# A change to a kernel

A Trainium2 kernel in raw Bass. Each change is traced through the code before it is run; then its result is given, and at the end why.

## The inputs

From the reference program:

~~~python
D_MODEL = 1024
BATCH = 1
SEQ = 512
DEPTH = 2
MEM_LEN = 256
N_EVEN = (DEPTH + 1) // 2
N_ODD = DEPTH // 2
MIX_WIDTH = D_MODEL
EPS = 1e-6
Q_BLOCK = 128
HGRN_DIM = 128
HGRN_WIDTH = MIX_WIDTH // 2
HGRN_HEADS = HGRN_WIDTH // HGRN_DIM
HGRN_CHUNK = 64
DIFF_WIDTH = MIX_WIDTH - HGRN_WIDTH
DIFF_HEADS = 4
DIFF_V_DIM = DIFF_WIDTH // DIFF_HEADS
DIFF_QK_DIM = DIFF_V_DIM // 2
FOX_WIDTH = MIX_WIDTH // 2
FOX_HEADS = 8
FOX_DIM = FOX_WIDTH // FOX_HEADS
CONV_CH = MIX_WIDTH - FOX_WIDTH
CONV_WIDTH = 31
XATTN_HEADS = 4
XATTN_DIM = D_MODEL // XATTN_HEADS
D_FF = 2816
EVEN_IN = 4 * HGRN_WIDTH + 3 * DIFF_WIDTH
EVEN_SPLITS = [HGRN_WIDTH, 2 * HGRN_WIDTH, 3 * HGRN_WIDTH, 4 * HGRN_WIDTH,
               4 * HGRN_WIDTH + DIFF_WIDTH, 4 * HGRN_WIDTH + 2 * DIFF_WIDTH]
ODD_IN = 3 * FOX_WIDTH + FOX_HEADS + 2 * CONV_CH
ODD_SPLITS = [FOX_WIDTH, 2 * FOX_WIDTH, 3 * FOX_WIDTH, 3 * FOX_WIDTH + FOX_HEADS,
              3 * FOX_WIDTH + FOX_HEADS + CONV_CH]
~~~

The reference program's inputs, by name, type and shape:

~~~text
x: float32 [1, 512, 1024]
mem: float32 [1, 256, 1024]
ffn_norm_pre: float32 [2, 2, 1024]
ffn_norm_post: float32 [2, 2, 1024]
ffn_w_gate: float32 [2, 2, 1024, 2816]
ffn_w_up: float32 [2, 2, 1024, 2816]
ffn_w_down: float32 [2, 2, 2816, 1024]
mix_norm_pre: float32 [2, 1024]
mix_norm_post: float32 [2, 1024]
even_w_in: float32 [1, 1024, 3584]
even_w_out: float32 [1, 1024, 1024]
hgrn_lb_logits: float32 [1, 512]
hgrn_norm_g: float32 [1, 512]
diff_lambda: float32 [1, 4, 64]
diff_norm_g: float32 [1, 512]
odd_w_in: float32 [1, 1024, 2568]
odd_w_out: float32 [1, 1024, 1024]
fox_f_bias: float32 [1, 8]
conv_w: float32 [1, 31, 512]
conv_b: float32 [1, 512]
conv_ln_g: float32 [1, 512]
conv_ln_b: float32 [1, 512]
xattn_norm_pre: float32 [2, 1024]
xattn_norm_post: float32 [2, 1024]
mem_norm_g: float32 [2, 1024]
xattn_w_q: float32 [2, 1024, 1024]
xattn_w_kv: float32 [2, 1024, 2048]
xattn_w_o: float32 [2, 1024, 1024]
~~~

## The kernel

This version passes the check below. Parts that the changes do not touch are left out, as marked.

~~~python
import math
from collections import Counter
import numpy as np
import concourse.bass as bass
from concourse import mybir
D = 1024
SEQ = 512
MEM = 256
FF = 2816
DEPTH = 2
assert (DEPTH + 1) // 2 == 1
P = 128
KT = D // P
TT = SEQ // P
# ... lines 15 to 20 left out
SPLIT_SLOTS = 4
LOOKAHEAD = 3
# ... lines 23 to 25 left out
CONV_W = 31
CONV_T = 4
# ... lines 28 to 30 left out
MEM_G, HGRN_G, DIFF_G, CONV_B, LN_G, LN_B, CONV_TAPS = 64, 80, 84, 88, 92, 96, 100
N_VEC = CONV_TAPS + CONV_W * CONV_T
def stages():
# ... lines 34 to 38 left out
    for l in range(DEPTH):
# ... lines 40 to 43 left out
        out.append(("mix_out", l, "late_kv" if late else None, 2, 4))
        out.append(("xq", l, None, 2, 4))
        out.append(("xo", l, None, 2, 4))
# ... lines 47 to 53 stand in the diff
CROSS_SLOT = [0, 2, 1, 3]
O_BANK = [6, 7, 4, 5]
def build(nc, A, out):
    f32, f32r, bf16, i8 = mybir.dt.float32, mybir.dt.float32r, mybir.dt.bfloat16, mybir.dt.int8
    ALU, ACT, AX = mybir.AluOpType, mybir.ActivationFunctionType, mybir.AxisListType
    MUL, ADD, SUB = ALU.mult, ALU.add, ALU.subtract
# ... lines 60 to 62 left out
    def place(name, shape, dt=f32, at=None, size=FLOAT):
        n = (int(np.prod(shape[1:])) * size + 31) // 32 * 32
        if at is None:
# ... lines 66 to 69 left out
    NB = 4 * SEQ
# ... lines 71 to 86 left out
    rsb = place("rsb", [P, SEQ])
# ... lines 88 to 101 left out
    rowsum = place("rowsum", [P, 2, 2])
    recip = place("recip", [P, 2, 2])
# ... lines 104 to 142 left out
    U0 = CONV_W - 1
    UN = CONV_T * (U0 + SEQ)
    u = place("u", [P, CONV_T, U0 + SEQ], f32, at(0))
    sg = place("sg", [P, CONV_T, SEQ], f32, at(UN))
    conv = place("conv", [P, CONV_T, SEQ], f32, at(UN + NB))
    c_q = place("c_q", [P, 4, SEQ], f32, at(UN + 2 * NB))
    c_k = place("c_k", [P, 4, SEQ], f32, at(UN + 3 * NB))
    c_v = place("c_v", [P, TT, SEQ], f32, at(UN + 4 * NB))
# ... lines 151 to 153 left out
    fox_probs = (place("fox_probs", [P, 2, 2, SEQ], f32, at(UN + 5 * NB + 1024)),
# ... lines 155 to 165 left out
    def sem(name):
        return nc.alloc_semaphore(name)
    x_loaded = [sem("first_half_loaded"), sem("second_half_loaded")]
    mem_loaded, rows_loaded, rest_loaded, small_loaded, stored = map(sem, (
        "mem_loaded", "rows_loaded", "rest_loaded", "small_loaded", "stored"))
    raw_full = [sem(f"raw_full{i}") for i in range(RAW_SLOTS)]
    hi_made, lo_made, pieces_used = map(sem, ("hi_made", "lo_made", "pieces_used"))
    bank_free = [sem("even_banks_free"), sem("odd_banks_free")]
    vector_step, scalar_step, pool_step = map(sem, ("vector_step", "scalar_step", "pool_step"))
    consts_ready, tables_ready, vec_ready, rest_ready, mem_squared, mem_scaled, memT_ready, lam_exp = map(sem, (
        "consts_ready", "tables_ready", "vec_ready", "rest_ready", "mem_squared", "mem_scaled", "memT_ready", "lam_exp"))
    transposed, x_transposed, post_gain_loaded, post_gain_used = map(sem, (
        "transposed", "x_transposed", "post_gain_loaded", "post_gain_used"))
    h_ready, xhi_ready, xlo_ready, m_hi_ready, m_lo_ready = map(sem, (
        "h_ready", "xhi_ready", "xlo_ready", "m_hi_ready", "m_lo_ready"))
    h_squared, ring_squared, ring_summed = map(sem, ("h_squared", "ring_squared", "ring_summed"))
    var_ready, rstd_ready, rstd_in_split, mean_ready, spread_ready, spread_used = map(sem, (
        "var_ready", "rstd_ready", "rstd_in_split", "mean_ready", "spread_ready", "spread_used"))
    gate_scaled, up_scaled, gate_silu, product_ready, mid_hi_ready, mid_lo_ready = map(sem, (
        "gate_scaled", "up_scaled", "gate_silu", "product_ready", "mid_hi_ready", "mid_lo_ready"))
    tile_done, y_ready, y_squared, proj_ready, v_ready, y_mixed = map(sem, (
        "tile_done", "y_ready", "y_squared", "proj_ready", "v_ready", "y_mixed"))
    scores_ready, negmax_ready, exp_done, probs_ready = map(sem, (
# ... lines 189 to 195 stand in the diff
        "decay_ready", "cross_ready", "cross_scores", "cross_copied", "cum_ready", "cum_hi_ready", "cum_lo_ready"))
    sigmoid_ready, conv_ready, conv_added, conv_summed, conv_centred, conv_scaled = map(sem, (
        "sigmoid_ready", "conv_ready", "conv_added", "conv_summed", "conv_centred", "conv_scaled"))
    y_silu, cv_scaled = sem("y_silu"), sem("cv_scaled")
    STAGES = stages()
    SQUARES_AT = [5, 9, 13]
    SPREAD_AT = [1, 2, 3, 4, 6, 10, 14]
    SCALED_AT = [n + 2 for n in SPREAD_AT]
    HI_AT = [n + 1 for n in SCALED_AT[:4]]
# ... lines 205 to 211 stand in the diff
    def straight(kind, ng):
        return A_GROUPS if kind == "even_in" else ng
    def group_pieces(kind, g, n, arg=None):
        return 1 if kind == "odd_in" and ODD_COLS[g][0] == "c_f" else \
# ... lines 216 to 219 left out
    def column_name(kind, g):
        return {"even_in": EVEN_COLS, "odd_in": ODD_COLS}[kind][g][0] if kind in ("even_in", "odd_in") else ""
    def from_h(kind, arg):
        return kind in ("even_in", "odd_in", "xq") or (kind == "gate_up" and arg[1] == 0)
# ... lines 224 to 227 left out
        return kind in ("mix_out", "xo") or (kind == "down" and arg[1] == 1)
# ... lines 229 to 241 left out
    for kind, l, arg, ng, n in STAGES:
# ... lines 243 to 252 left out
    class Engine:
# ... lines 254 to 257 left out
        def run(self, ins, s=None, n=1):
            s = self.chain if s is None else s
            self.made[s.name] += n
            ins.then_inc(s, n)
            self.last = (s, self.made[s.name])
        def own(self):
            self.eng.wait_ge(*self.last)
        def await_(self, s, n=1):
            self.seen[s.name] += n
            self.eng.wait_ge(s, self.seen[s.name])
        def release_banks(self):
            self.eng.wait_ge(*self.last).then_inc(bank_free[self.group % 2], 1)
        def group_done(self):
            self.eng.wait_ge(pieces_used, self.piece + SPLIT_SLOTS)
# ... lines 272 to 278 left out
    def _(sp):
# ... lines 280 to 282 left out
        def load_rest():
# ... lines 284 to 291 left out
            sp.dma_start(lam_in[:], A["diff_lambda"].broadcast_to([P, 4, 64])).then_inc(small_loaded, 16)
            with nc.allow_non_contiguous_dma("eight biases, one to a partition"):
                sp.dma_start(fbias[:, 0:1], A["fox_f_bias"].rearrange("o h -> h o")).then_inc(small_loaded, 16)
        def load(base, g, halves):
            slot = base % RAW_SLOTS
            if not isinstance(base, int) or base >= RAW_SLOTS or not isinstance(g, int) or g:
                sp.wait_ge(lo_made, base + 1 + 4 * g)
# ... lines 299 to 325 left out
        piece = ended = 0
        for kind, l, arg, ng, np_ in STAGES:
# ... lines 328 to 371 left out
            if ends_sublayer(kind, arg):
                sp.wait_ge(pieces_used, first_piece + 1 + SPLIT_SLOTS)
                if ended:
                    sp.wait_ge(post_gain_used, ended)
                sp.dma_start(post_gain[:], post_gain_rows(kind, l, arg).broadcast_to([P, D])).then_inc(post_gain_loaded, 16)
# ... lines 377 to 384 left out
    def _(pool):
        E = Engine(pool, pool_step)
# ... lines 387 to 429 left out
        for kind, l, arg, ng, np_ in STAGES:
# ... lines 431 to 436 left out
            if kind == "gate_up":
                def multiply(n):
                    pool.wait_ge(gate_silu, n)
                    pool.wait_ge(up_scaled, n)
                    g.tensor_tensor(up[:], gate[:], up[:], MUL).then_inc(product_ready, 1)
# ... lines 442 to 471 left out
    def _(act):
        E = Engine(act, scalar_step)
        a = nc.scalar.activation
        def split(n):
            slot = n % RAW_SLOTS
            act.wait_ge(raw_full[slot], 32 * (n // RAW_SLOTS + 1))
            act.wait_ge(pieces_used, n + 1)
            gains = piece_gain[n]
            if gains is None:
                a(flat(whi[:, slot]), flat(raw[:, slot]), ACT.Copy).then_inc(hi_made, 1)
                return
            hi, full = piece_rows(whi, slot, len(gains)), piece_rows(raw, slot, len(gains))
            for k, c in enumerate(gains):
                last = a(hi[:, k, :], full[:, k, :], ACT.Copy, scale=vec[:, c:c + 1])
            last.then_inc(hi_made, 1)
# ... lines 487 to 506 left out
        def square_tile(kind, bank, t, done):
            if t == TT - 1:
                act.wait_ge(pieces_used, done)
# ... lines 510 to 512 left out
        def close_sublayer(kind, n, n_stage):
            first, second = 4 * (E.group % 2), 4 * ((E.group + 1) % 2)
            done = E.piece + SPLIT_SLOTS
            split_next()
            if kind != "down":
                act.wait_ge(pieces_used, done)
# ... lines 519 to 557 left out
        def input_hi(k, ready=None):
            if ready is not None:
                E.await_(ready)
            E.run(a(xhi[:, k, :], y[:, k, :], ACT.Copy), xhi_ready)
        softplus_last = [None]
        def softplus_step(n):
# ... lines 564 to 567 left out
            elif n == 1:
                E.run(a(soft[:], soft[:], ACT.Exp, scale=-1.0))
# ... lines 570 to 573 left out
        def memory_input(l, ks=range(KT)):
            for k in ks:
                E.run(a(m_hi[l % 2][:, k, :], memT[:, k, :], ACT.Copy,
                        scale=vec[:, MEM_G + l * KT + k:MEM_G + l * KT + k + 1]), m_hi_ready)
        def exponents_of(nk_of, probs):
            t0 = E.seen[probsT_ready.name]
            def exponents(i):
# ... lines 581 to 583 left out
                nk = nk_of(i)
                for m in range(2):
                    E.run(a(probs[:, i % 2, m, 0:nk], PS[:, 2 * (i % 2) + m, 0:nk], ACT.Exp,
# ... lines 587 to 604 stand in the diff
                    E.run(a(dst, src, ACT.Copy), o_copied)
                if 1 <= i <= n_steps:
                    E.await_(probsT_ready)
                    if i >= 2:
# ... lines 609 to 622 stand in the diff
            src = src.rearrange("l j (k p) -> (l j k) p", p=P) if len(src.shape) == 3 else \
                src.rearrange("l (k p) -> (l k) p", p=P)
            act.dma_start(rows[r:r + src.shape[0], 0, :], src).then_inc(rows_loaded, 16)
            r += src.shape[0]
        assert r == MEM_G
        for b in range(2):
# ... lines 629 to 632 left out
            split(b)
        split(2)
# ... lines 635 to 637 left out
        split(3)
# ... lines 639 to 652 left out
        for n_stage, (kind, l, arg, ng, np_) in enumerate(STAGES):
# ... lines 654 to 657 left out
            if kind == "gate_up":
                for g in range(ng):
# ... lines 660 to 668 left out
                    a(mid_hi[:, 2 * g:2 * g + 2, :], up[:], ACT.Copy).then_inc(mid_hi_ready, 1)
# ... lines 670 to 673 left out
            for g in range(straight(kind, ng)):
# ... lines 675 to 678 left out
                for kp in range(3 if arg == "late_kv" else 0, group_pieces(kind, g, np_, arg)):
# ... lines 680 to 683 left out
                    if column_name(kind, g) == "a_q":
                        softplus_step(kp)
                    if kind == "xq" and g == 1 and kp >= 2:
# ... lines 687 to 698 stand in the diff
                if kind == "down":
                    E.seen[y_ready.name] += TT
                elif name in TOKEN_MAJOR:
                    dst = {"a_i": a_v, "b_v": b_v, "c_v": c_v}[name]
                    E.group_done()
                    for t in range(TT):
                        if name == "c_v" and t % 2:
                            continue
                        E.run(a(dst[:, t, :], PS[:, bank + t, :], ACT.Copy, scale=rstd_in[:, t:t + 1]), v_ready)
                    if name == "c_v":
                        E.await_(cv_scaled, 2)
                    E.release_banks()
                else:
                    E.await_(proj_ready)
                    if name == "a_f":
                        E.run(a(a_k[:], a_b[:], ACT.Sigmoid, scale=-1.0))
                    elif name == "a_g":
                        E.run(a(a_g[:], a_g[:], ACT.Silu))
                    elif name == "d_g":
                        E.run(a(sg[:], sg[:], ACT.Sigmoid), sigmoid_ready)
                    elif name == "c_f":
                        E.run(a(c_z[:, 1, :], c_z[:, 0, :], ACT.Abs))
                        E.own()
                        E.run(a(c_z[:, 1, :], c_z[:, 1, :], ACT.Exp, scale=-1.0))
# ... lines 723 to 727 left out
            if kind == "even_in":
                base, done = E.piece, LOOKAHEAD
# ... lines 730 to 734 left out
                for n in range(len(LEVELS) + 1):
# ... lines 736 to 738 left out
                    done = split_to(done, b_pieces(n) + LOOKAHEAD)
# ... lines 740 to 745 left out
                done = split_to(done, 12 + LOOKAHEAD)
# ... lines 747 to 764 left out
                exponents = exponents_of(lambda i: (i % TT + 1) * P, even_probs[0])
                copy_cross(0)
                memory_input(l, range(0, 4))
                copy_cross(1)
                memory_input(l, range(4, KT))
                exponents(0)
                copy_o(0)
                copy_o(1)
                exponents(1)
                copy_o(2)
                copy_o(3)
                def meanwhile(i):
                    if i >= TT + 1 and (i - TT - 1) % TT == 0:
                        E.own()
                        square_into_ring(y[:, 4 + (i - TT - 1) // TT, :])
                    if i in HI_AT:
                        input_hi(HI_AT.index(i), y_mixed)
                attention(16, lambda i: i % TT + 1,
                          lambda i: (y[:, 4 + i // TT, i % TT * P:(i % TT + 1) * P], PS[:, 6, 0:P]),
                          exponents, even_probs[1], meanwhile, l, True)
                E.group_done()
                for k in range(len(HI_AT), KT):
                    input_hi(k, y_mixed)
            if kind == "odd_in":
# ... lines 789 to 799 stand in the diff
                    square_into_ring(conv[:, c, :])
                split_next()
                split_next()
                for c in range(CONV_T):
                    E.await_(conv_scaled)
                    E.run(a(conv[:, c, :], conv[:, c, :], ACT.Silu, scale=vec[:, LN_G + c:LN_G + c + 1],
                            bias=vec[:, LN_B + c:LN_B + c + 1]), y_silu)
                    E.own()
                    E.run(a(xhi[:, 4 + c, :], conv[:, c, :], ACT.Copy), xhi_ready)
                act.wait_ge(pieces_used, E.piece + 1 + SPLIT_SLOTS)
                copy_kv(l, KV_GROUPS - 1)
            if kind == "xq":
                attention(8, lambda i: 2 * MT,
                          lambda i: (y[:, 4 * (i // TT):4 * (i // TT) + 4, i % TT * P:(i % TT + 1) * P],
                                     PS[:, 6 + i % 2, :].rearrange("p (a j) -> p a j", j=P)),
                          exponents, x_probs[l % 2][1], lambda i: input_hi(i - TT - 2) if i >= TT + 2 else None, None, True)
                E.own()
                for k in range(4, KT):
                    input_hi(k)
    @block.vector
    def _(dve):
        E = Engine(dve, vector_step)
        v = nc.vector
        def split(n):
            slot = n % RAW_SLOTS
            dve.wait_ge(hi_made, n + 1)
            gains = piece_gain[n]
            if gains is None:
                v.tensor_tensor(flat(wlo[:, slot]), flat(raw[:, slot]), flat(whi[:, slot]).bitcast(f32),
                                SUB).then_inc(lo_made, 1)
                return
            lo, hi, full = [piece_rows(t, slot, len(gains)) for t in (wlo, whi, raw)]
            for k, c in enumerate(gains):
                last = v.scalar_tensor_tensor(out=lo[:, k, :], in0=full[:, k, :], scalar=vec[:, c:c + 1],
                                              in1=hi[:, k, :].bitcast(f32), op0=MUL, op1=SUB)
            last.then_inc(lo_made, 1)
# ... lines 836 to 845 left out
        def input_lo(k, src=None):
            E.await_(xhi_ready)
            E.run(v.tensor_tensor(xlo[:, k, :], y[:, k, :] if src is None else src, xhi[:, k, :].bitcast(f32), SUB),
                  xlo_ready)
# ... lines 850 to 869 left out
        def close_sublayer(kind, n, n_stage):
            first, second = 4 * (E.group % 2), 4 * ((E.group + 1) % 2)
            done = E.piece + SPLIT_SLOTS
# ... lines 873 to 890 left out
            def add_second(t):
                if kind != "down":
                    return
                if t == TT - 1:
                    dve.wait_ge(pieces_used, done + n)
# ... lines 896 to 908 left out
            def update(t, made, parts=1):
                dve.wait_ge(*made)
                E.await_(rstd_ready)
                for n_part in range(parts):
                    part = h[:, t, n_part * D // parts:(n_part + 1) * D // parts]
                    E.run(v.scalar_tensor_tensor(out=part, in0=y_rows[:, t, n_part * D // parts:(n_part + 1) * D // parts],
                                                 scalar=rstd[:, t:t + 1], in1=part, op0=MUL, op1=ADD), h_ready)
            if kind == "down":
                dve.wait_ge(pieces_used, done)
# ... lines 918 to 956 left out
            split(E.piece + LOOKAHEAD)
            open_lo(2, x_banks[2])
# ... lines 959 to 965 stand in the diff
                                      axis=AX.X, op=ALU.max, negate=True), negmax_ready)
# ... lines 967 to 973 stand in the diff
                    E.run(v.tensor_scalar(p1, p1, recip[:, j, 1:2], lam[:, 6:7], MUL, MUL))
                    E.own()
                    E.run(v.scalar_tensor_tensor(out=p0, in0=p0, scalar=recip[:, j, 0:1], in1=p1,
                                                 op0=MUL, op1=ADD), probs_ready)
                else:
# ... lines 979 to 996 stand in the diff
            E.run(v.tensor_copy(vec[:, 0:MEM_G], PS[:, 0, 0:MEM_G]), vec_ready)
            E.own()
        def copy_rest(bank):
            E.await_(transposed)
            E.run(v.tensor_copy(vec[:, MEM_G:N_VEC], PS[:, bank, 0:N_VEC - MEM_G]), rest_ready)
            E.own()
            E.run(v.tensor_scalar(vec[:, DIFF_G:DIFF_G + 4], vec[:, DIFF_G:DIFF_G + 4], 1.0 - LAM_INIT, None, MUL))
            E.own()
        def lambda_sums():
            dve.wait_ge(small_loaded, 32)
            E.run(v.tensor_tensor(lam_in[:, 0:4:2, :], lam_in[:, 0:4:2, :], lam_in[:, 1:4:2, :], MUL))
            E.own()
            E.run(v.tensor_reduce(out=lam[:, 0:2], in_=lam_in[:, 0:4:2, :], axis=AX.X, op=ADD), lam_exp)
        def memory_variance():
            E.await_(mem_squared, 3)
            E.run(v.tensor_scalar(var[:, 8:8 + MT], lam[:, 4:6], 1.0 / D, EPS, MUL, ADD), var_ready)
            E.run(v.tensor_tensor(lam[:, 7:8], lam[:, 3:4], lam[:, 2:3], SUB))
            E.own()
            E.run(v.tensor_scalar(lam[:, 6:7], lam[:, 7:8], -LAM_INIT, None, ADD))
        def memory_scale():
            E.seen[rstd_ready.name] += 1
            dve.wait_ge(rstd_ready, E.seen[rstd_ready.name])
            for t in range(MT):
                E.run(v.tensor_scalar(mem_in[:, t, :], mem_in[:, t, :], rstd[:, 8 + t:9 + t], None, MUL), mem_scaled)
# ... lines 1021 to 1039 left out
        def convolve(n):
            for _ in range(n):
                next(conv_left, None)
# ... lines 1043 to 1056 left out
        for n_stage, (kind, l, arg, ng, np_) in enumerate(STAGES):
# ... lines 1058 to 1060 left out
            if kind == "gate_up":
                for g in range(ng):
# ... lines 1063 to 1083 left out
                    rows_scale = rsb[:].unsqueeze(1).broadcast_to([P, 2, SEQ])
                    v.tensor_tensor(gate[:], PS[:, bank:bank + 2, :], rows_scale, MUL).then_inc(gate_scaled, 1)
                    if mids > 1:
                        dve.wait_ge(mid_lo_ready, mids - 1)
                    v.tensor_tensor(up[:], PS[:, bank + 2:bank + 4, :], rows_scale, MUL).then_inc(up_scaled, 1)
# ... lines 1089 to 1097 left out
            if kind == "odd_in":
                E.run(v.memset(u[:, :, 0:U0], 0.0))
            if kind == "even_in":
                E.await_(tables_ready)
                E.run(v.tensor_copy(head_sel[:], head_sel_f[:]))
                E.run(v.tensor_scalar(alibi[:], position[:], slope[:, 0:1], None, MUL))
                E.own()
            for g in range(straight(kind, ng)):
                bank = 4 * (E.group % 2)
                name = column_name(kind, g)
# ... lines 1108 to 1110 left out
                for kp in range(3 if arg == "late_kv" else 0, group_pieces(kind, g, np_, arg)):
# ... lines 1112 to 1115 left out
                    if stats and (g, kp) == (0, 1):
                        input_spread(other)
                    if kind == "xq" and g == 1 and kp == 2:
# ... lines 1119 to 1133 stand in the diff
                            E.run(v.scalar_tensor_tensor(out=logf[:], in0=a_b[:], scalar=0.0, in1=soft[:],
                                                         op0=ALU.min, op1=SUB))
                            logf_made = E.last
                        dve.wait_ge(*logf_made)
                        for t in range(TT):
                            tok = slice(t * P, (t + 1) * P)
                            E.run(v.tensor_tensor_scan(a_b[:, kp, tok], ones[:], logf[:, kp, tok], 0.0, MUL, ADD))
# ... lines 1141 to 1147 left out
                elif name == "c_v":
                    E.group_done()
                    for t in range(1, TT, 2):
                        E.run(v.tensor_scalar(c_v[:, t, :], PS[:, bank + t, :], rstd_in[:, t:t + 1], None, MUL),
# ... lines 1152 to 1154 left out
                elif name == "c_f":
                    E.group_done()
                    E.run(v.tensor_tensor(c_z[:, 0, :], PS[0:FOX_HEADS, bank, :], rsb[0:FOX_HEADS, :], MUL))
# ... lines 1158 to 1162 left out
                    E.own()
                    E.run(v.tensor_tensor_scan(c_z[:, 2, :], ones[0:FOX_HEADS, 0:1].broadcast_to([FOX_HEADS, SEQ]),
                                               c_z[:, 0, :], 0.0, MUL, ADD))
                    E.own()
                    E.run(v.tensor_scalar(c_z[:, 0, :], c_z[:, 2, :], -1.0, None, MUL), cum_ready)
                    E.await_(cum_hi_ready)
                    E.run(v.tensor_tensor(cum_lo[:], c_z[:, 0, :], cum_hi[:].bitcast(f32), SUB), cum_lo_ready)
                else:
                    E.group_done()
                    dst = {"a_f": a_b, "a_q": a_q, "a_g": a_g, "d_g": sg, "c_q": c_q, "c_k": c_k}.get(name)
# ... lines 1173 to 1188 stand in the diff
                E.run(v.memset(scoresT[:], 0.0))
                base, done = E.piece, LOOKAHEAD
                b_bank = 4 * (E.group % 2)
                level_bank = 4 - b_bank
                def split_to(done, n):
                    for p in range(done, n):
                        split(base + p)
                    return n
                def b_group(dst, bank, scale):
                    E.piece += 4
                    E.group_done()
                    E.run(v.scalar_tensor_tensor(out=dst[:], in0=PS[:, bank:bank + 4, :], scalar=scale,
                                                 in1=rsb[:].unsqueeze(1).broadcast_to([P, 4, SEQ]), op0=MUL, op1=MUL),
# ... lines 1202 to 1237 left out
                for n in range(n_levels + 1):
# ... lines 1239 to 1244 left out
                    done = split_to(done, b_pieces(n) + LOOKAHEAD)
# ... lines 1246 to 1263 left out
                done = split_to(done, 12 + LOOKAHEAD)
# ... lines 1265 to 1278 left out
                def meanwhile(i):
# ... lines 1280 to 1287 left out
                    if i in SCALED_AT:
                        scale_head(SCALED_AT.index(i), 5)
                    if i - 1 in HI_AT:
                        input_lo(HI_AT.index(i - 1))
                memory_lo(l, range(0, 4))
                attention(16, *softmax_of(lambda i: (i % TT + 1) * P, True, even_probs[0]), True, meanwhile, True)
                E.group_done()
                for k in range(len(HI_AT), 7):
                    input_lo(k)
# ... lines 1297 to 1299 left out
                E.seen[rstd_ready.name] += 5
                scale_head(7, other + 1)
# ... lines 1302 to 1311 stand in the diff
                E.await_(conv_summed)
                E.run(v.tensor_scalar(var[:, 0:TT], PS[:, other, 0:TT], 1.0 / (CONV_T * P), None, MUL), mean_ready)
                E.await_(spread_ready)
# ... lines 1315 to 1322 left out
                for c in range(CONV_T):
                    E.run(v.tensor_tensor(conv[:, c, :], conv[:, c, :], PS[:, other + 2, :], MUL), conv_scaled)
                dve.wait_ge(pieces_used, E.piece + 1 + SPLIT_SLOTS)
                for k in range(4, KT):
                    input_lo(k, conv[:, k - 4, :])
            if kind == "xq":
                attention(8, maximum, normalize, False, lambda i: input_lo(i - TT - 3) if i >= TT + 3 else None,
                          started=True)
                for k in range(2, KT):
                    input_lo(k)
    @block.tensor
    def _(pe):
        E = Engine(pe, None)
# ... lines 1336 to 1340 left out
        def kv_piece(l, base, i):
            g, kp = divmod(i, 2)
            weights(base + i)
            if kp == 0:
                if g == KV_GROUPS - 1 and l % 2:
                    pass
                elif g:
                    E.await_(kv_copied)
                else:
                    E.seen[m_lo_ready.name] += KT
                    pe.wait_ge(m_lo_ready, E.seen[m_lo_ready.name])
            slot = (base + i) % SPLIT_SLOTS
            wh, wl = [t[:, slot].rearrange("p a (b n) -> p (a b) n", n=256) for t in (whi, wlo)]
            for j in range(4):
                k = 4 * kp + j
                for c in range(2):
                    cols = slice(c * P, (c + 1) * P)
                    w_parts = (wh[:, j, cols], wl[:, j, cols]) if g < 4 else (wh[:, j, :], wl[:, j, :])
                    m_parts = (m_hi[l % 2][:, k, :], m_lo[l % 2][:, k, :]) if g < 4 else \
                        (m_hi[l % 2][:, k, cols], m_lo[l % 2][:, k, cols])
                    parts = w_parts + m_parts if g < 4 else m_parts + w_parts
                    last = three(PS[:, 7, c * 256:(c + 1) * 256], *parts, k == 0 and c == 0, k == KT - 1 and c == 1,
                                 skip_group_check=True)
            last.then_inc(pieces_used, 1)
# ... lines 1365 to 1405 left out
        def last_group(bank, n_kp, src_hi, src_lo, ready, opens):
            base, lead = E.piece, n_kp - SPLIT_SLOTS
# ... lines 1408 to 1411 left out
            for kp in range(lead):
                piece(kp, range(TT)).then_inc(pieces_used, 1)
# ... lines 1414 to 1421 left out
            for kp in range(lead, lead + 2):
                piece(kp, (2, 3)).then_inc(pieces_used, 1)
# ... lines 1424 to 1428 left out
            for kp in range(lead + 2, n_kp):
                piece(kp, (3,)).then_inc(pieces_used, 1)
            E.piece += n_kp
        def first_group(ended):
            base, bank, other = E.piece, 4 * (E.group % 2), 4 * ((E.group + 1) % 2)
# ... lines 1434 to 1456 left out
            for kp in range(whole):
                pe.wait_ge(xlo_ready, ready + 2 * TT)
                piece(kp, TOKENS[1], stop=kp == whole - 1).then_inc(pieces_used, 4 - kp if kp == whole - 1 else 1)
# ... lines 1460 to 1468 left out
        def scores_of(qk):
            e0 = E.seen[exp_done.name]
            def scores(i):
                if i >= 2:
                    pe.wait_ge(exp_done, e0 + 2 * (i - 1))
# ... lines 1474 to 1480 stand in the diff
            for i in range(n_steps):
                bl = blocks(i)
                E.await_(probs_ready, len({m for m, _ in bl}))
                if i >= 1:
                    pe.wait_ge(probsT_copied, c0 + i)
                for n, (m, kt) in enumerate(bl):
                    last = nc.tensor.transpose(blocks_of(4, 6)[:, n, :], probs[:, i % 2, m, kt * P:(kt + 1) * P],
                                               ident[:])
                E.run(last, probsT_ready)
                if i + 2 < n_steps:
# ... lines 1491 to 1505 stand in the diff
            E.seen[o_copied.name] = o0 + n_steps
            pe.wait_ge(exp_done, e0 + 2 * n_steps)
            pe.wait_ge(o_copied, o0 + n_steps)
        def weights(base, g=0):
            pe.wait_ge(lo_made, base + 1 + RAW_SLOTS + 4 * g)
        def feature_major(slot, kp, n_kp, bank, src_hi, src_lo, k_of, n=SEQ):
# ... lines 1512 to 1534 left out
        pe.wait_ge(consts_ready, 1).then_inc(pieces_used, SPLIT_SLOTS)
# ... lines 1536 to 1555 left out
        for n_stage, (kind, l, arg, ng, np_) in enumerate(STAGES):
# ... lines 1557 to 1564 left out
            if kind == "gate_up":
                def body(base, g, group, n):
                    bank = 4 * (group % 2)
                    for kp in range(4):
# ... lines 1569 to 1573 left out
                        feature_major(slot, kp, 4, bank, xhi, xlo, lambda a_, b_: 2 * a_ + b_).then_inc(pieces_used, 1)
# ... lines 1575 to 1599 left out
            for g in range(straight(kind, ng)):
                wait_banks(E.group)
                if kind == "mix_out" and g == 1:
                    pe.wait_ge(*((head_scaled, KT) if l % 2 == 0 else (conv_scaled, CONV_T)))
# ... lines 1604 to 1610 left out
                if ends_sublayer(kind, arg) and g == 1:
                    if arg == "late_kv":
                        E.await_(kv_copied)
# ... lines 1614 to 1625 left out
                for n_piece in range(n_kp):
# ... lines 1627 to 1638 left out
                    else:
                        pe.wait_ge(xlo_ready, x_ready + (KT if name == "c_f" else 2 * kp + 2))
# ... lines 1641 to 1643 left out
                    last.then_inc(pieces_used, 1)
# ... lines 1645 to 1656 left out
                    if name == "c_v" and kp == 1:
                        wait_banks(E.group + 1)
                        E.await_(cum_lo_ready)
                        def forget_scores(i):
                            pair, qb = i // TT, i % TT
                            nk = (qb + 1) * P
# ... lines 1663 to 1688 left out
            if kind == "even_in":
                base = E.piece
# ... lines 1691 to 1693 left out
                def b_piece(p):
# ... lines 1695 to 1701 left out
                    last.then_inc(pieces_used, 1)
                done = 0
# ... lines 1704 to 1744 left out
                def qk(i):
                    hd, qb = i // TT, i % TT
                    nk = (qb + 1) * P
# ... lines 1748 to 1756 left out
                def pv(i, o):
# ... lines 1758 to 1762 left out
                def meanwhile(i):
# ... lines 1764 to 1766 left out
                    if i in SQUARES_AT:
                        pe.wait_ge(head_scaled, 4 + SQUARES_AT.index(i))
                        square_sums(5, 0)
                    if i in SPREAD_AT:
                        k = SPREAD_AT.index(i)
                        if 1 <= k < 4:
                            pe.wait_ge(head_scaled, k)
# ... lines 1774 to 1788 left out
                kv_piece(l, E.piece, 0)
                E.await_(o_copied, 2)
                attention(16, scores, lambda i: [(0, kt) for kt in range(i % TT + 1)], pv, even_probs, meanwhile, l, True)
            if kind == "odd_in":
                def pv(i, o):
                    pair, qb = i // TT, i % TT
                    for m in range(2):
                        c = (2 * pair + m) * 64
                        for kt in range(qb + 1):
                            last = mm(o[64 * m:64 * m + 64, 0:P], c_v[:, kt, c:c + 64],
                                      fox_probs[1][:, m * (qb + 1) + kt, :], start=kt == 0, stop=kt == qb)
                    return last
# ... lines 1801 to 1807 stand in the diff
                    for m in range(2):
                        for half in range(2):
                            n = 2 * m + half
                            c = (4 * pair + n) * P
                            for kt in range(MT):
                                last = mm(o[:, n * P:(n + 1) * P], x_v[l % 2][:, kt, c:c + P], x_probs[l % 2][1][:, 2 * m + kt, :],
                                          start=kt == 0, stop=kt == MT - 1)
# ... lines 1815 to 1817 left out
                attention(8, lambda i: scores(i) if i > 2 else None,
                          lambda i: [(m, kt) for m in range(2) for kt in range(MT)], pv, x_probs[l % 2])
# ... lines 1820 to 1837 left out
~~~

## The check

Each version is built for the chip and then run in the instruction-level simulator with its race detector on. The run must end, and the outputs must be finite and agree with the reference within bounds. A version can fail by a data race, a semaphore race, a deadlock, NaN or inf, wrong values, a read of memory that it has not written, or a refusal by the build. The simulator fills memory that was never written with NaN and refuses most reads of bytes that still belong to an earlier tile. The race detector takes semaphore waits and drains, with what follows from them, as order. Queue order serves between TensorE's matmuls and transposes, except in the row-tile case below; on another engine it does not order a compute instruction's write after an earlier compute instruction's read, whatever the distance. It also counts as data races, when nothing orders them, two engines on one PSUM bank and 32-partition quadrant, reads included; two matmuls from different row tiles of one tiling mode into one bank and quadrant; and two Pool instructions in which different Q7 cores both read or both write the same 16 partitions, the cores being counted from each operand's start partition. A wait on an engine's compute instruction covers its earlier compute instructions. Most reads of SBUF or PSUM bytes last written under another tensor's name are refused, padding included.

## Change 1, to the kernel above

~~~diff
--- before.py
+++ after.py
@@ -47,7 +47,7 @@
         ffn(l, 1)
     return out
 EVEN_COLS = [("a_f", 512), ("a_q", 0), ("a_g", 1536), ("a_i", 1024), ("b_q", 2048), ("b_k", 2560), ("b_v", 3072)]
-ODD_COLS = [("d_a", 1544), ("d_g", 2056), ("c_f", 1536), ("c_q", 0), ("c_k", 512), ("c_v", 1024)]
+ODD_COLS = [("d_g", 2056), ("c_f", 1536), ("d_a", 1544), ("c_q", 0), ("c_k", 512), ("c_v", 1024)]
 TOKEN_MAJOR = ("a_i", "b_v", "c_v")
 LEVELS = [64, 32, 16, 8, 4, 2, 1]
 CROSS = [(1, 0), (2, 1), (3, 2), (2, 0), (3, 1), (3, 0)]
@@ -189,7 +189,7 @@
         "scores_ready", "negmax_ready", "exp_done", "probs_ready"))
     probsT_ready, probsT_copied, o_ready, o_copied = map(sem, (
         "probsT_ready", "probsT_copied", "o_ready", "o_copied"))
-    head_scaled, kv_copied = sem("head_scaled"), sem("kv_copied")
+    head_scaled, kv_copied, recip_ready = sem("head_scaled"), sem("kv_copied"), sem("recip_ready")
     softplus_ready, level_diff, level_exp, level_ready, level_scores, level_merged = map(sem, (
         "softplus_ready", "level_diff", "level_exp", "level_ready", "level_scores", "level_merged"))
     decay_ready, cross_ready, cross_scores, cross_copied, cum_ready, cum_hi_ready, cum_lo_ready = map(sem, (
@@ -205,7 +205,7 @@
     ADDED = 4
     TOKENS = [slice(0, HALF), slice(HALF, SEQ)]
     KV_PIECES = 2 * KV_GROUPS
-    FOX_LAG = 2
+    FOX_KV_AT = [0, 1, 2, 4, 5, 6, 8, 9, 10, 11, 12, 13, 14, 15]
     A_GROUPS = 4
     def b_pieces(n):
         return min(2 + n, 12)
@@ -587,18 +587,24 @@
                             bias=negmax[:, i % 2, m:m + 1],
                             accum_out=rowsum[:, i % 2, m:m + 1]), exp_done)
             return exponents
+        def normalize_fox(i):
+            E.await_(recip_ready)
+            nk = (i % TT + 1) * P
+            for m in range(2):
+                part = fox_probs[0][:, i % 2, m, 0:nk]
+                E.run(a(part, part, ACT.Copy, scale=recip[:, i % 2, m:m + 1]), probs_ready)
         def copy_kv(l, g):
             k = x_k[l % 2][:, 2 * g:2 * g + 2, :] if g < 4 else x_v[l % 2][:, :, (g - 4) * 256:(g - 3) * 256]
             E.run(a(k, PS[:, 7, :].rearrange("p (a n) -> p a n", n=256), ACT.Copy), kv_copied)
         def attention(n_steps, n_blocks, o_copy, exponents, probsT, meanwhile=None, kv_layer=None, started=False,
-                      kv_lag=0):
-            base, kv_count = E.piece, KV_PIECES - kv_lag
+                      kv_at=range(KV_PIECES), normalize=None, y_parts=0):
+            base = E.piece
             o0 = E.seen[o_ready.name]
             for i in range(n_steps + 2):
                 if i < n_steps and (i >= 2 or not started):
                     exponents(i)
-                if kv_layer is not None and 1 <= i - kv_lag <= kv_count:
-                    split(base + i - kv_lag + LOOKAHEAD - 1)
+                if kv_layer is not None and i - 1 in kv_at:
+                    split(base + kv_at.index(i - 1) + LOOKAHEAD)
                 if i >= 2:
                     E.await_(o_ready)
                     dst, src = o_copy(i - 2)
@@ -609,14 +615,19 @@
                         act.wait_ge(o_ready, o0 + i - 1)
                     n = n_blocks(i - 1)
                     E.run(a(probsT[:, 0:n, :], blocks_of(4, 6)[:, 0:n, :], ACT.Copy), probsT_copied)
-                if kv_layer is not None:
-                    if 2 <= i - kv_lag <= kv_count and i % 2 == 0:
-                        act.wait_ge(pieces_used, base + i - kv_lag + SPLIT_SLOTS)
-                        copy_kv(kv_layer, (i - kv_lag) // 2 - 1)
+                if normalize is not None and 2 <= i < n_steps:
+                    normalize(i)
+                if kv_layer is not None and i - 1 in kv_at and kv_at.index(i - 1) % 2 == 1:
+                    n = kv_at.index(i - 1)
+                    act.wait_ge(pieces_used, base + n + 1 + SPLIT_SLOTS)
+                    copy_kv(kv_layer, n // 2)
+                if i >= TT + 2 and (i - TT - 2) % TT == 0 and (i - TT - 2) // TT < y_parts:
+                    E.own()
+                    input_hi((i - TT - 2) // TT)
                 if meanwhile is not None:
                     meanwhile(i)
             if kv_layer is not None:
-                E.piece += kv_count
+                E.piece += len(kv_at)
         r = 0
         for name in ("ffn_norm_pre", "mix_norm_pre", "xattn_norm_pre"):
             src = A[name]
@@ -687,12 +698,16 @@
                         if kp == 2:
                             exponents = exponents_of(lambda i: MEM, x_probs[l % 2][0])
                         exponents(kp - 2)
+                    if column_name(kind, g) == "d_a":
+                        memory_input(l, range(2 * kp, 2 * kp + 2))
                     if column_name(kind, g) == "c_v":
-                        memory_input(l, range(2 * kp, 2 * kp + 2))
                         if kp == 2:
                             exponents = exponents_of(lambda i: (i % TT + 1) * P, fox_probs[0])
                         if kp >= 2:
                             exponents(kp - 2)
+                        if kp == 3:
+                            normalize_fox(0)
+                            normalize_fox(1)
                 name = column_name(kind, g)
                 if ends_sublayer(kind, arg):
                     continue
@@ -789,11 +804,10 @@
                 E.group_done()
                 attention(16, lambda i: 2 * (i % TT + 1),
                           lambda i: (y[:, i // TT, i % TT * P:(i % TT + 1) * P], PS[:, 6, 0:P]),
-                          exponents, fox_probs[1], None, l, True, FOX_LAG)
+                          exponents, fox_probs[1], None, l, True, FOX_KV_AT, normalize_fox, 3)
                 E.group_done()
                 E.own()
-                for k in range(4):
-                    input_hi(k)
+                input_hi(3)
                 split_next()
                 for c in range(CONV_T):
                     E.await_(conv_centred)
@@ -959,7 +973,7 @@
             input_variance()
             open_lo(3, x_banks[3])
             split_rstd()
-        def softmax_of(nk_of, differential, probs):
+        def softmax_of(nk_of, differential, probs, reciprocal_only=False):
             def maximum(i):
                 E.await_(scores_ready)
                 E.run(v.tensor_reduce(out=negmax[:, i % 2, :], in_=PS[:, 2 * (i % 2):2 * (i % 2) + 2, 0:nk_of(i)],
@@ -967,7 +981,9 @@
             def normalize(i):
                 j, nk = i % 2, nk_of(i)
                 E.await_(exp_done, 2)
-                E.run(v.reciprocal(recip[:, j, :], rowsum[:, j, :]))
+                E.run(v.reciprocal(recip[:, j, :], rowsum[:, j, :]), recip_ready if reciprocal_only else None)
+                if reciprocal_only:
+                    return
                 E.own()
                 p0, p1 = probs[:, j, 0, 0:nk], probs[:, j, 1, 0:nk]
                 if differential:
@@ -979,18 +995,23 @@
                     E.run(v.tensor_scalar(p0, p0, recip[:, j, 0:1], None, MUL), probs_ready)
                     E.run(v.tensor_scalar(p1, p1, recip[:, j, 1:2], None, MUL), probs_ready)
             return maximum, normalize
-        def attention(n_steps, maximum, normalize, differential, meanwhile=None, with_kv=False, started=False, kv_lag=0):
+        def attention(n_steps, maximum, normalize, differential, meanwhile=None, with_kv=False, started=False,
+                      kv_at=range(KV_PIECES), y_parts=0, recip_first=False):
             for i in range(2 if started else 0, n_steps + 1):
+                if recip_first and i >= 3:
+                    normalize(i - 1)
                 if i < n_steps:
                     maximum(i)
-                if i >= 1:
+                if i >= 1 and not recip_first:
                     normalize(i - 1)
                 if meanwhile is not None:
                     meanwhile(i)
-                if with_kv and i - kv_lag >= 1:
-                    split(E.piece + LOOKAHEAD - 1 + i - kv_lag)
+                if with_kv and i - 1 in kv_at:
+                    split(E.piece + LOOKAHEAD + kv_at.index(i - 1))
+                if i >= TT + 3 and (i - TT - 3) % TT == 0 and (i - TT - 3) // TT < y_parts:
+                    input_lo((i - TT - 3) // TT)
             if with_kv:
-                E.piece += KV_PIECES - kv_lag
+                E.piece += len(kv_at)
         dve.wait_ge(consts_ready, 1).then_inc(lo_made, RAW_SLOTS)
         def copy_gains():
             E.await_(transposed)
@@ -1119,15 +1140,21 @@
                         maximum, normalize = softmax_of(lambda i: MEM, False, x_probs[l % 2][0])
                         maximum(0)
                     if name == "c_v" and kp == 2:
-                        maximum, normalize = softmax_of(lambda i: (i % TT + 1) * P, False, fox_probs[0])
+                        maximum, normalize = softmax_of(lambda i: (i % TT + 1) * P, False, fox_probs[0], True)
                         maximum(0)
                     if (kind == "xq" and g == 1 or name == "c_v") and kp == 3:
                         maximum(1)
                         normalize(0)
-                    if name == "c_v":
+                    if name == "d_a":
                         memory_lo(l, range(2 * kp, 2 * kp + 2))
+                    if name == "d_a" and kp == 1:
+                        E.await_(sigmoid_ready)
+                        E.run(v.tensor_tensor(sg[:], sg[:], rsb[:].unsqueeze(1).broadcast_to([P, 4, SEQ]), MUL))
+                        E.own()
                     if kind == "odd_in" and g >= 3:
-                        convolve(5 if g < 5 else 2)
+                        convolve(5 if g < 4 else 4)
+                    if name == "c_v" and kp == 3:
+                        normalize(1)
                     if name == "a_g":
                         if kp == 0:
                             E.await_(softplus_ready)
@@ -1173,16 +1200,14 @@
                     dst = dst[:] if dst is not None else u[:, :, U0:] if name == "d_a" else \
                         x_q[l % 2][:, 4 * g:4 * g + 4, :]
                     scale = {"c_q": 0.125}.get(name, 0.0625 if kind == "xq" else None)
-                    rows_scale = rsb[:].unsqueeze(1).broadcast_to([P, 4, SEQ])
+                    rows_scale = rsb[:].unsqueeze(1).broadcast_to([P, 4, SEQ]) if name != "d_a" else sg[:]
                     if scale is None:
                         E.run(v.tensor_tensor(dst, PS[:, bank:bank + 4, :], rows_scale, MUL), proj_ready)
                     else:
                         E.run(v.scalar_tensor_tensor(out=dst, in0=PS[:, bank:bank + 4, :], scalar=scale,
                                                      in1=rows_scale, op0=MUL, op1=MUL), proj_ready)
                     E.release_banks()
-                    if name == "d_g":
-                        E.await_(sigmoid_ready)
-                        E.run(v.tensor_tensor(u[:, :, U0:], u[:, :, U0:], sg[:], MUL))
+                    if name == "d_a":
                         E.own()
                 E.group += 1
             if kind == "even_in":
@@ -1302,10 +1327,10 @@
                 input_lo(7)
             if kind == "odd_in":
                 E.group_done()
-                attention(16, maximum, normalize, False, lambda i: convolve(3 if i < 3 else 6), True, True, FOX_LAG)
+                attention(16, maximum, normalize, False, lambda i: convolve(3 if i < 3 else 5), True, True, FOX_KV_AT, 3,
+                          True)
                 E.group_done()
-                for k in range(4):
-                    input_lo(k)
+                input_lo(3)
                 convolve(CONV_T * CONV_W)
                 split_next()
                 other = 4 * ((E.group + 1) % 2)
@@ -1474,7 +1499,7 @@
                 E.run(qk(i), scores_ready)
             return scores
         def attention(n_steps, scores, blocks, pv, buffers=fox_probs, meanwhile=None, kv_layer=None, kv_started=False,
-                      kv_lag=0):
+                      kv_at=range(KV_PIECES)):
             probs, _ = buffers
             e0 = E.seen[exp_done.name]
             c0, o0 = E.seen[probsT_copied.name], E.seen[o_copied.name]
@@ -1491,15 +1516,15 @@
                     scores(i + 2)
                 if meanwhile is not None:
                     meanwhile(i)
-                if kv_layer is not None and i >= kv_lag and (i > 0 or not kv_started):
-                    kv_piece(kv_layer, E.piece, i - kv_lag)
+                if kv_layer is not None and i in kv_at and (i > 0 or not kv_started):
+                    kv_piece(kv_layer, E.piece, kv_at.index(i))
                 pe.wait_ge(probsT_copied, c0 + i + 1)
                 n_banks = 1 if kv_layer is not None else 2
                 if i >= n_banks:
                     pe.wait_ge(o_copied, o0 + i + 1 - n_banks)
                 E.run(pv(i, PS[:, 6 + i % n_banks, :]), o_ready)
             if kv_layer is not None:
-                E.piece += KV_PIECES - kv_lag
+                E.piece += len(kv_at)
                 E.await_(kv_copied)
             E.seen[exp_done.name] = e0 + 2 * n_steps
             E.seen[probsT_copied.name] = c0 + n_steps
@@ -1801,7 +1826,7 @@
                 scores(2)
                 wait_banks(E.group + 1)
                 attention(16, lambda i: scores(i) if i > 2 else None,
-                          lambda i: [(m, kt) for m in range(2) for kt in range(i % TT + 1)], pv, kv_layer=l, kv_lag=FOX_LAG)
+                          lambda i: [(m, kt) for m in range(2) for kt in range(i % TT + 1)], pv, kv_layer=l, kv_at=FOX_KV_AT)
             if kind == "xq":
                 def pv(i, o):
                     pair = i // TT
~~~

### Trace

1. The hunks in order.
 - `ODD_COLS` becomes d_g, c_f, d_a, c_q, c_k, c_v.
 - A semaphore `recip_ready` is new.
 - `FOX_LAG = 2` gives way to `FOX_KV_AT`, 14 step numbers.
 - ScalarE: `normalize_fox` scales `fox_probs[0]` by `recip`. `attention` takes `kv_at`, `normalize`, `y_parts`. `memory_input` moves from c_v to d_a. `normalize_fox(0)` and `(1)` run at c_v kp 3. The fox call passes the new arguments, and only `input_hi(3)` stays after it.
 - VectorE: `softmax_of` may stop after the reciprocal. `attention` takes `kv_at`, `y_parts`, `recip_first`. `memory_lo` moves to d_a, `sg` is multiplied by `rsb`, `convolve` counts change, `normalize(1)` is added, and `u` is written from PSUM times `sg`. The fox call changes, and only `input_lo(3)` stays.
 - TensorE: `attention` issues `kv_piece` at the steps in `kv_at`.

2. Does d_g first break the gating? At g=0 VectorE writes `sg` = PS × `rsb` with `proj_ready`, and ScalarE awaits it and runs Sigmoid with `sigmoid_ready`. At d_a kp 1 VectorE does `E.await_(sigmoid_ready)`, multiplies `sg` by `rsb` in place, then `E.own()`. At the end of d_a it writes `u[:, :, U0:]` from four banks times `sg`. One tensor input is in PSUM and one in SBUF, which the Trainium skill's PSUM page permits (at most one tensor input from PSUM). The await, the own and the trailing `E.own()` for d_a close this before `convolve` starts at g=3.

3. Do the moved memory pieces still cover everything? With kp 0..3, `range(2 * kp, 2 * kp + 2)` gives 0..7, all KT=8, on both engines. `kv_piece` with g=0 waits `m_lo_ready` for KT increments. The placement of `m_hi` is in lines left out, so an overlay there cannot be judged.

4. Is `normalize_fox` ordered? `exponents(i)` makes two `exp_done` increments. VectorE `normalize(i)` awaits 2 and runs the reciprocal into `recip[:, j, :]` with `recip_ready`. ScalarE awaits that before scaling in place, so both the exponentials and the reciprocals are behind it: VectorE's wait on `exp_done` comes back to ScalarE through `recip_ready`. The counts: `normalize(0)` and `normalize(1)` at c_v kp 3, then for i=3..16 `normalize(i - 1)`, steps 2..15. That makes 16. ScalarE: two at c_v, then `2 <= i < n_steps`, 14 more. Also 16.
 At i=2 ScalarE needs recip(2), which VectorE makes at the start of its i=3, after maximum(2). maximum(2) needs scores(2), already started. TensorE awaits `len({m})` = 2 `probs_ready` per step, and two are made. The counts agree.

5. Are TensorE's pieces and ScalarE's copies in step? `kv_at` maps steps 0,1,2,4,5,6,8,9,10,11,12,13,14,15 to pieces 0..13. ScalarE at i handles step i-1. Piece 1 (step 1) is copied at i=2, piece 3 (step 4) at i=5, piece 13 (step 15) at i=16. Seven copies follow for groups 0..6. Piece 2 at TensorE step 2 awaits `kv_copied`, made at ScalarE i=2, which depends on step 1 only. No cycle appears here. For the even call `range(KV_PIECES)` gives what the old lines gave.

6. ScalarE's hi splits: `range(n_steps + 2)` runs i=0..17, so i-1=0 falls at i=1 and `split(base + 0 + LOOKAHEAD)` runs. Over the 14 entries it makes base+3 to base+16, that is 14 increments of `hi_made`.

7. VectorE's lo splits: does the loop visit the same steps? The loop is `for i in range(2 if started else 0, n_steps + 1)`. The fox call is `attention(16, maximum, normalize, False, lambda..., True, True, FOX_KV_AT, 3, True)`, so with_kv and started are both True and i runs 2..16. The condition is `i - 1 in kv_at`.
 - i=2: i-1=1, index 1, `split(E.piece + 4)`.
 - i=3: index 2, `split(E.piece + 5)`.
 - i=4: 3 is not in the list.
 - i=5: index 3, `split(E.piece + 6)`.
 - i=16: i-1=15, index 13, `split(E.piece + 16)`.
 Index 0 needs i=1, which the loop never reaches. Thirteen splits are made, yet `E.piece += len(kv_at)` adds 14. `split(E.piece + 3)` is absent.

8. Does some other line make that split? The old condition `i - kv_lag >= 1` with lag 2 began at i=3 with `split(E.piece + LOOKAHEAD)`, the same piece base+3, and made 14 by i=16. The preceding lines are unchanged in this respect, so nothing before the loop had made base+3. `convolve` only advances `conv_left`, and the `split_next()` after the loop uses the advanced `E.piece`. The even call passes started as its default False, so its loop does include i=1. The gap is real.

9. What follows at piece base+3? Each VectorE split increments `lo_made` by one, and waits are absolute: `pe.wait_ge(lo_made, base + 1 + RAW_SLOTS + 4 * g)`. At kv piece 3 TensorE waits for base+4+RAW_SLOTS. Before the loop the count is base+3+RAW_SLOTS, and `split(base + 4)` at i=2 raises it to base+4+RAW_SLOTS, so the wait passes. TensorE then reads a `wlo` slot still holding an earlier piece's residue. It was written under the same name, so no refusal follows; the values of that key group are slightly off.

10. Is the stale slot a race? The next write of that slot waits on `hi_made`, which follows ScalarE's `pieces_used` wait for piece base+3. Loads into raw wait on `lo_made`, now one later than intended, which is safe in order. Nothing unordered is seen.

11. Does the shortfall stop the run? From here every wait on piece m is met only after the split of m+1. With LOOKAHEAD 3 that slack lets the following pieces run. The deficit never recovers, as the printed increments are one per split. The last weight piece N-1 needs `lo_made` to reach N+RAW_SLOTS, but the total is N-1+RAW_SLOTS. TensorE then waits for ever, and `stored` cannot follow. SP's load waits lag by one as well, but do not block earlier as far as the printed lines show.

12. Remaining places: VectorE `input_lo` runs at i=7, 11, 15 for three parts; ScalarE `input_hi` at i=6, 10, 14, after the fourth, eighth and twelfth o copies. Part 0's last copy, step 3, is made at i=5, and `E.own()` precedes the read. The fourth part stays after the loop.

13. Weighing: the missing lo split is certain on every schedule. It raises no error where it happens and yields a wrong residue, but the run itself should not end, since a wait on `lo_made` is one short for good. The forecast is a hang, with wrong values as the second possibility if lines left out make up the count.

Verdict before the run: it deadlocks (chance of passing: 4 in 100).

### Result

The version deadlocked.

~~~text
DeadlockException: Deadlock detected!
simulate(): machine quiescent with 17 timeline(s) still parked — deadlock:
  core 0 I-1332: parked on SemWait { wait: SyncWait { sync_type: semaphore, id: 112, ant_name: Some("lo_made"), wait_mode: sem_ge_imm, wait_value: Some(315), wait_reg: None }, receive_overhead_ns: 0 }
  core 0 I-16633: parked on SemWait { wait: SyncWait { sync_type: semaphore, id: 112, ant_name: Some("lo_made"), wait_mode: sem_ge_imm, wait_value: Some(315), wait_reg: None }, receive_overhead_ns: 12 }
  core 0 I-1991: parked on SemWait { wait: SyncWait { sync_type: semaphore, id: 139, ant_name: Some("var_ready"), wait_mode: sem_ge_imm, wait_value: Some(34), wait_reg: None }, receive_overhead_ns: 35 }
  core 0 I-4234: parked on SemWait { wait: SyncWait { sync_type: semaphore, id: 151, ant_name: Some("tile_done"), wait_mode: sem_ge_imm, wait_value: Some(16), wait_reg: None }, receive_overhead_ns: 4 }
[cut]
~~~

## Trying a fix

Step 7 names the fault: with `started` True, the VectorE loop begins at 2 and misses index 0. The two parked `lo_made` waits for 315 fit that lasting shortfall; the cut message names no engines. Index 0's split belongs before the fox call; VectorE's other printed call with `with_kv`, the even one, visits every index.

~~~diff
--- before.py
+++ after.py
@@ -1328,4 +1328,5 @@
             if kind == "odd_in":
                 E.group_done()
+                split(E.piece + LOOKAHEAD)
                 attention(16, maximum, normalize, False, lambda i: convolve(3 if i < 3 else 5), True, True, FOX_KV_AT, 3,
                           True)
~~~

VectorE now makes 14 splits, base+3 to base+16, in ScalarE's order, matching `E.piece`. ScalarE makes the hi half of base+3 at i=1, before it needs `maximum(2)`, so waiting for `hi_made` ahead of the loop closes no cycle. The printed counts of `recip_ready`, `probs_ready` and `xhi_ready` agree. The remaining risk is a race that the hang hid, chiefly over the placements of `m_hi` and `fox_probs[1]` in left-out lines. Chance of passing: 83 in 100.

The patched version passed the check.

The pass confirms that the missing split was the fault and bears out the forecast; the patched version was not run on a chip. It cures the fault, since TensorE now reads a residue made for piece base+3. It gives up one overlap: `maximum(2)` now waits for ScalarE's half of that piece. `attention` itself would still skip index 0 in another started call with `with_kv`, though no such call is printed.

## Why change 1 failed

The rule comes from the code: `lo_made` counts splits, and waits on it are absolute, so VectorE must split every weight piece once, in this loop or elsewhere. The old kernel was protected by its lag of 2: its first split fell at i = 3, inside the shortened loop. A chip would be harmed too: the semaphore arithmetic hangs there as well, and the Trainium skill's page on debugging hangs lists unsatisfiable semaphore waits as a cause.

The trace in hindsight. The forecast before the first run was right. Step 7 decided it, and its counts hold. Steps 8 and 9 correctly exclude another source for the split and show the first wait passing on a stale residue. The pass of the patched version bears out the missing split; the stale residue follows from the code and was not seen in a run.

Step 5 is false in "depends on step 1 only": ScalarE at i=2 runs `normalize(i)` before `copy_kv`, so that copy also needs the exponentials and the reciprocal of step 2. No cycle follows, since neither of them waits for that copy.

Step 11's hang follows from the arithmetic, but its placing at "last weight piece N-1" is likely false. For piece b SP's load waits for b + 1 and TensorE's `weights` for b + 1 + RAW_SLOTS. If the two waiters at 315 are these, SP still has a piece to load that lies RAW_SLOTS beyond the one at which TensorE stands, so the stall comes before the last weight piece. The result confirms the hang on `lo_made`, not that place. Step 3's question about where `m_hi` lies rested on lines left out.

To carry over. When a change moves counted work to other steps of a loop, run each engine's own loop from its real first index, compare the number of semaphore increments issued with the amount by which the piece counter advances, and look for lines elsewhere that make up a difference.
